# A change to a kernel

A Trainium2 kernel in Tile. Each change is traced through the code before it is run; then its result is given, and at the end why.

## The inputs

From the reference program:

~~~python
D_MODEL = 1024
BATCH = 1
SEQ = 256
DEPTH = 2
DEC_BATCH = 1
DEC_SEQ = 256
PAST_LEN = 128
N_META = 16
GRID_W = 64
BLOCK = 128
PAD = BLOCK - N_META
RET_HEADS = 4
RET_QK_DIM = 128
RET_V_DIM = 256
ATT_HEADS = 8
ATT_KV_HEADS = 2
ATT_HEAD_DIM = 128
D_FF = ((8 * D_MODEL + 3 * 256 - 1) // (3 * 256)) * 256
ROPE_BASE = 10000.0
NORM_EPS = 1e-6
RET_QK_W = RET_HEADS * RET_QK_DIM
RET_V_W = RET_HEADS * RET_V_DIM
ATT_Q_W = ATT_HEADS * ATT_HEAD_DIM
ATT_KV_W = ATT_KV_HEADS * ATT_HEAD_DIM
IN_SPLITS = (RET_QK_W, RET_QK_W, RET_V_W, RET_V_W, ATT_Q_W, ATT_KV_W, ATT_KV_W, D_MODEL, D_MODEL)
IN_WIDTH = RET_QK_W * 2 + RET_V_W * 2 + ATT_Q_W + ATT_KV_W * 2 + D_MODEL * 2
kernel_name = "hybrid_retention_gqa_encoder"
_drawn_inputs = setup_inputs
def setup_inputs(seed: int = 0) -> dict:
    key = jax.random.key(seed)
    ks = jax.random.split(key, 20)
    nrm = jax.random.normal
    base_decay = 5.0 + jnp.arange(RET_HEADS, dtype=jnp.float32)
    return {
        'x_prompt': nrm(ks[0], (BATCH, SEQ, D_MODEL), jnp.float32),
        'x_sample': nrm(ks[1], (DEC_BATCH, DEC_SEQ, D_MODEL), jnp.float32),
        'meta_tokens': nrm(ks[2], (N_META, D_MODEL), jnp.float32),
        'norm_mix': 1.0 + 0.02 * nrm(ks[3], (DEPTH, D_MODEL), jnp.float32),
        'w_in': nrm(ks[4], (DEPTH, D_MODEL, IN_WIDTH), jnp.float32) * D_MODEL ** -0.5,
        'ret_decay': base_decay[None, None, :] + 0.1 * nrm(ks[5], (DEPTH, 2, RET_HEADS), jnp.float32),
        'q_norm': 1.0 + 0.02 * nrm(ks[6], (DEPTH, ATT_HEAD_DIM), jnp.float32),
        'k_norm': 1.0 + 0.02 * nrm(ks[7], (DEPTH, ATT_HEAD_DIM), jnp.float32),
        'w_ret_o': nrm(ks[8], (DEPTH, RET_V_W, D_MODEL), jnp.float32) * RET_V_W ** -0.5,
        'w_att_o': nrm(ks[9], (DEPTH, ATT_Q_W, D_MODEL), jnp.float32) * ATT_Q_W ** -0.5,
        'w_out': nrm(ks[10], (DEPTH, D_MODEL, D_MODEL), jnp.float32) * D_MODEL ** -0.5,
        'norm_ffn': 1.0 + 0.02 * nrm(ks[11], (DEPTH, D_MODEL), jnp.float32),
        'w_ffn_in': nrm(ks[12], (DEPTH, D_MODEL, 2 * D_FF), jnp.float32) * D_MODEL ** -0.5,
        'w_ffn_out': nrm(ks[13], (DEPTH, D_FF, D_MODEL), jnp.float32) * D_FF ** -0.5,
        'norm_final': 1.0 + 0.02 * nrm(ks[14], (D_MODEL,), jnp.float32),
    }
def setup_inputs(seed=0):
    import zlib
    import numpy as np
    out = dict(_drawn_inputs(seed))
    spreads = {}
    factors = {'norm_mix': 2.756, 'q_norm': 8.0, 'k_norm': 8.0, 'norm_ffn': 2.759, 'norm_final': 2.874}
    for name, (base, spread) in spreads.items():
        noise = np.random.default_rng([zlib.crc32(name.encode()), seed]).standard_normal(out[name].shape)
        drawn = base * np.exp(spread * noise) if base else spread * noise
        out[name] = __import__('jax').numpy.asarray(drawn.astype(out[name].dtype))
    for name, factor in factors.items():
        out[name] = (out[name] * factor).astype(out[name].dtype)
    return out
~~~

## The kernel

This version passes the check below.

~~~python
import math
from contextlib import ExitStack
import numpy as np
import concourse.bass as bass
import concourse.tile as tile
from concourse import mybir
from concourse.masks import make_identity
F32 = mybir.dt.float32
F16 = mybir.dt.float16
I32 = mybir.dt.int32
F32R = mybir.dt.float32r
AF = mybir.ActivationFunctionType
ALU = mybir.AluOpType
AX = mybir.AxisListType
PSUM = bass.MemoryType.PSUM
DRAM = bass.MemoryType.DRAM
P = 128
D = 1024
KT = 8
S = 256
M = 16
N = S + M
DEPTH = 2
DFF = 2816
NF = DFF // P
EPS = 1e-6
QSC = 128.0 ** -0.5
GROUPS = ((0, 8), (8, 15), (15, 22))
DW = 16 + 128 + 272
BOTH, WARM, NSOLO = 2, 14, (4, 2)
NST, NK = 3, 4
NWK = ((8, 0, 5), (4, 2, 5))
NAO = ((2, 0, 2), (2, 2, 2), (2, 0, 2), (2, 2, 0))
NW, AHEAD, NTMP, NLIN = 4, 2, ((8, 0), (4, 4)), 3
DV, DS, DT, DO, DR, DN = 1, 3, 3, 2, 2, 1
FQ = (((2, 2), (2, 2), (2, 2), (1, 2), (1, 1), (1, 1), (1, 1), (1, 0)),
      ((4,), (4,), (4,), (4,), (4,), (2,), (2,), (2,)))
W_IN = {}
for _n, _c in (("rq", 4), ("rk", 4), ("rv", 8), ("rg", 8), ("aq", 8), ("ak", 2), ("av", 2), ("gr", 8), ("ga", 8)):
    W_IN[_n] = sum(c for _, c in W_IN.values())
    W_IN[_n] = (W_IN[_n], _c)
W_IN = {k: o for k, (o, _) in W_IN.items()}
NCST = (2 * DEPTH + 1) * KT + 2 * DEPTH + DEPTH * 8
KCH = ((16, 128, 0), (144, 128, 1))
def tables():
    f = np.float32
    lin = np.arange(64, dtype=f) * (f(1) / f(63))
    lin[-1] = 1
    ret_inv = np.power(10000.0, -lin.astype(np.float64)).astype(f)
    ax_inv = (10000.0 ** (-np.arange(32, dtype=np.float64) * 2.0 / 64)).astype(f)
    pos = np.arange(N, dtype=f)
    ra = (pos[:, None] * ret_inv[None, :]).astype(f)
    zeros = np.zeros(M, f)
    rows = np.concatenate([zeros, np.repeat(np.arange(S // 64, dtype=f), 64)])
    cols = np.concatenate([zeros, np.tile(np.arange(64, dtype=f), S // 64)])
    rowa = (rows[:, None] * ax_inv[None, :]).astype(f)
    cola = (cols[:, None] * ax_inv[None, :]).astype(f)
    def cs(a):
        a = a.astype(np.float64).T
        return np.cos(a).astype(f), np.sin(a).astype(f)
    c, s = cs(ra)
    tab = [np.concatenate([c, c]), np.concatenate([s, -s])]
    cr, sr = cs(rowa)
    cc, sc = cs(cola)
    tab += [np.concatenate([cr, cr, cc, cc]), np.concatenate([-sr, sr, -sc, sc])]
    rope = np.ascontiguousarray(np.stack(tab, axis=1))
    w = np.arange(DW, dtype=f)[None, :] - f(144) - np.arange(P, dtype=f)[:, None]
    rel = np.ascontiguousarray(np.stack([np.maximum(w, 0), np.maximum(-w, 0)], axis=1))
    return rope.astype(f), rel.astype(np.float16)
def hybrid_kernel(tc, ctx, a, y_dram):
    nc = tc.nc
    V, A, T, G = nc.vector, nc.scalar, nc.tensor, nc.gpsimd
    const = ctx.enter_context(tc.tile_pool(name="const", bufs=1))
    act = ctx.enter_context(tc.tile_pool(name="act", bufs=1))
    wts = ctx.enter_context(tc.tile_pool(name="wts", bufs=1))
    rows = ctx.enter_context(tc.tile_pool(name="rows", bufs=1))
    sml = ctx.enter_context(tc.tile_pool(name="sml", bufs=24))
    psl = ctx.enter_context(tc.tile_pool(name="psl", bufs=NLIN, space=PSUM))
    pss = ctx.enter_context(tc.tile_pool(name="pss", bufs=1, space=PSUM))
    psa = ctx.enter_context(tc.tile_pool(name="psa", bufs=6 - NLIN, space=PSUM))
    dpool = ctx.enter_context(tc.tile_pool(name="dpool", bufs=1, space=DRAM))
    def f32(t):
        return t.bitcast(F32)
    def lin(name="lin"):
        return psl.tile([P, 512], F32, tag="lin", name=name)
    def att(name="att"):
        return psa.tile([P, 512], F32, tag="att", name=name)
    def tmpt(name):
        return E["tmp"].tile([P, N], F32, tag="t", name=name, bufs=E["nt"][0])
    def small(name, w=1):
        return sml.tile([P, w], F32, tag="s", name=name)
    def grid(tag, dtype, pool=act, n=KT):
        t = pool.tile([P, n, 2, N], dtype, tag=tag, name=tag)
        return [t[:, :, 0], t[:, :, 1], t[:, :, :, M:]]
    def at(g, s, j, c0):
        return g[s][:, j] if s == BOTH else g[s][:, j, c0:]
    def of(ps, s, c0):
        return ps.rearrange("p (s n) -> p s n", s=2) if s == BOTH else ps[:, c0:N]
    def scratch(name, s, c0):
        if s == BOTH:
            return E["tmp"].tile([P, 2, S], F32, tag="t2", name=name, bufs=E["nt"][1])
        return tmpt(name)[:, c0:]
    def tab(i, s, c0, q=slice(None)):
        if s == BOTH:
            t = rope[q, i, M:].unsqueeze(1)
            return t.to_broadcast([t.shape[0], 2, S])
        return rope[q, i, c0:]
    E = {"h": grid("f", F32)}
    def open_tmp(l):
        if l:
            E["ct"].close()
        E["ct"], E["nt"] = ExitStack(), NTMP[l]
        E["tmp"] = E["ct"].enter_context(tc.tile_pool(name=f"tmp{l}", bufs=1))
    open_tmp(0)
    cst = const.tile([P, NCST], F32, name="cst")
    rope = const.tile([P, 4, N], F32, name="rope")
    nc.gpsimd.dma_start(cst, a["cst"])
    ident = const.tile([P, P], F32, name="ident")
    ones = const.tile([P, P], F32, name="ones")
    V.memset(ones, 1.0)
    make_identity(nc, ident)
    lnscb = const.tile([P, 1], F32, name="lnscb")
    V.memset(lnscb, math.log(QSC))
    ng = (2 * DEPTH + 1) * KT
    gains = cst[:, :ng].rearrange("p (g k) -> p g k", k=KT)
    qkg = cst[:, ng:ng + 2 * DEPTH]
    dec = cst[:, ng + 2 * DEPTH:]
    v80s = [const.tile([80, P], F32R, name=f"v80_{i}") for i in range(5)]
    p80s = [const.tile([80, N], F32R, name=f"p80_{i}") for i in range(2)]
    pm80s = [const.tile([80, 64], F32R, name=f"pm80_{i}") for i in range(2)]
    for t in v80s + p80s + pm80s:
        G.memset(f32(t), 0.0)
    turn = {"v": 0, "p": 0, "m": 0}
    def nxt(kind, ring):
        turn[kind] += 1
        return ring[(turn[kind] - 1) % len(ring)]
    lg = const.tile([P, DEPTH * 8], F32, name="lg")
    def decays():
        A.activation(lg, dec, AF.Exp, scale=-math.log(2.0))
        V.tensor_scalar(lg, lg, -1.0, 1.0, ALU.mult, ALU.add)
        A.activation(lg, lg, AF.Ln)
    def unit_ap(key):
        l, kind, j = key
        if kind == "ao":
            return a["w_att_o"][l, j], KT
        if kind == "ro":
            return a["w_ret_o"][l, j], KT
        if kind == "wo":
            return a["w_out"][l, j], KT
        if kind == "fa":
            return a["w_ffn_in"][l, j], KT
        if kind == "fu":
            return a["w_ffn_in"][l, NF + j], KT
        if kind[:2] == "fo":
            f0, f1 = GROUPS[int(kind[2:])]
            return a["w_ffn_out"][l, j][:, f0:f1], f1 - f0
        return a["w_in"][l, W_IN[kind] + j], KT
    wq, wready = [], {}
    def prefetch(n):
        while len(wready) < min(n, len(wq)):
            key = wq[len(wready)]
            ap, kt = unit_ap(key)
            wh = wts.tile([P, KT, P], F32R, tag="wh", name="wh", bufs=NW)
            wl = wts.tile([P, KT, P], F32R, tag="wl", name="wl", bufs=NW)
            for k in range(0, kt, NK):
                n = min(NK, kt - k)
                st = wts.tile([P, NK, P], F32, tag="st", name="wst", bufs=NST)
                nc.sync.dma_start(st[:, :n], ap[:, k:k + n])
                A.copy(wh[:, k:k + n], st[:, :n])
                V.tensor_tensor(wl[:, k:k + n], st[:, :n], f32(wh)[:, k:k + n], ALU.subtract)
            wready[key] = (wh, wl, kt)
    def mm(ps, key, hi, lo, s, c0):
        prefetch(wq.index(key) + 1 + AHEAD)
        wh, wl, kt = wready[key]
        out = of(ps, s, c0)
        for k in range(kt):
            T.matmul(out, wh[:, k], at(hi, s, k, c0), start=(k == 0), stop=False)
            T.matmul(out, wh[:, k], at(lo, s, k, c0), start=False, stop=False)
            T.matmul(out, wl[:, k], at(hi, s, k, c0), start=False, stop=(k == kt - 1))
    def split(dst_hi, dst_lo, src):
        A.copy(dst_hi, src)
        V.tensor_tensor(dst_lo, src, f32(dst_hi), ALU.subtract)
    def tanh(out, ps):
        A.activation(out, ps, AF.Tanh, scale=0.5)
    def mean_eps(x, ss, n):
        V.tensor_scalar(x, ss, 1.0 / n, EPS, ALU.mult, ALU.add)
    def rsqrt(ss, n, c=1.0, rows=P):
        x = small("rx", ss.shape[1])[:rows]
        mean_eps(x, ss, n)
        return newton(x, c)
    def newton(x, c):
        rows, m = x.shape
        r, w = (small(nm, m)[:rows] for nm in ("rr", "rw"))
        f = 0.375 * c
        V.tensor_scalar(r.bitcast(I32), x.bitcast(I32), -0.5, float(0x5F3759DF), ALU.mult, ALU.add)
        V.tensor_tensor(w, r, r, ALU.mult)
        V.scalar_tensor_tensor(w, w, -0.5 * f, x, ALU.mult, ALU.mult)
        V.scalar_tensor_tensor(r, w, 1.5 * f, r, ALU.add, ALU.mult)
        V.tensor_tensor(w, r, r, ALU.mult)
        V.scalar_tensor_tensor(w, w, 1.0 / (f * f), x, ALU.mult, ALU.mult)
        V.scalar_tensor_tensor(w, w, -10.0 / 3, w, ALU.add, ALU.mult)
        V.scalar_tensor_tensor(r, w, 5.0, r, ALU.add, ALU.mult)
        return r
    def colsum(sqs, c0, n, c=1.0, out=None):
        ps = att("css")
        for j, sq in enumerate(sqs):
            T.matmul(ps[:, c0:N], ones, sq, start=(j == 0), stop=(j == len(sqs) - 1))
        r = rows.tile([P, N], F32, tag="r", name="r", bufs=2) if out is None else out
        b = rows.tile([P, S + 32], F32, tag="rb", name="rb")
        nb = 8
        V.transpose(b[:, :S], ps[:, M:N])
        if c0 == 0:
            nb = 9
            V.transpose(b[:, S:], ps[:, :32])
        y = rsqrt(b[:, :nb * 32].rearrange("p (b j) -> p b j", j=32)[:, :, 0], n, c)
        if c0 == 0:
            V.transpose(r[:, :32], y[:, 8:9].to_broadcast([P, 32]))
        V.transpose(r[:, M:], y[:, :8].unsqueeze(2).to_broadcast([P, 8, 32]))
        return r
    acc = {}
    def norm_add(s, ht, c0, j):
        sq = scratch("sq", s, c0)
        A.activation(sq, ht, AF.Square)
        if j == 0:
            if s != 1:
                acc["t"] = rows.tile([P, 2, N], F32, tag="acc", name="acc")[:, :, c0:]
            if s != BOTH:
                acc[s] = [acc["t"][:, s]]
            else:
                acc[0], acc[1], acc[BOTH] = [acc["t"][:, 0]], [acc["t"][:, 1]], [acc["t"]]
            V.tensor_copy(acc[s][0], sq)
        elif j == KT - 1:
            acc[s].append(sq)
        else:
            V.tensor_tensor(acc[s][0], acc[s][0], sq, ALU.add)
    def norm_apply(s, gi, c0):
        r = colsum(acc.pop(s), c0, D)
        for k in range(KT):
            later(k // 2 if s else 0, norm_split, s, gi, c0, r, k)
        due(slot[0])
    def norm_split(s, gi, c0, r, k):
        t = tmpt("xn")[:, c0:]
        V.scalar_tensor_tensor(t, E["h"][s][:, k, c0:], gains[:, gi, k:k + 1], r[:, c0:], ALU.mult, ALU.mult)
        split(E["xh"][s][:, k, c0:], E["xl"][s][:, k, c0:], t)
    prog, steps, slot = [], [], [0]
    def later(d, f, *args):
        steps.append((slot[0] + d, f, args))
    def due(upto):
        while True:
            i = next((i for i, x in enumerate(steps) if x[0] <= upto), None)
            if i is None:
                return
            _, f, args = steps.pop(i)
            f(*args)
    def flush(kinds):
        while True:
            i = next((i for i, x in enumerate(steps) if x[1] in kinds), None)
            if i is None:
                return
            _, f, args = steps.pop(i)
            f(*args)
    def L(key, s, post):
        prog.append((key, s, post))
    def do(f, *args):
        prog.append((None, f, args))
    def layer(l):
        first = l == 0
        q0 = 0 if first else M
        st = {}
        def m0(s, c0=0):
            return M if first and s else c0
        def open_mixer():
            E["xh"], E["xl"] = grid("xh", F32R), grid("xl", F32R)
        def open_att():
            E["nqk"], E["nqk2"], E["nv"] = NWK[l]
            if not first:
                E["c1"].close()
                open_tmp(l)
            if not first:
                E["oh"], E["ol"] = grid("oh", F32R), grid("ol", F32R)
            E["sg"] = grid("f", F32)
            E["cm"], E["c1"] = ExitStack(), ExitStack()
            mpp = E["cm"].enter_context(tc.tile_pool(name=f"mp{l}", bufs=1))
            E["mp"] = grid("mp", F32, pool=mpp)
            E["wk"] = E["c1"].enter_context(tc.tile_pool(name=f"wka{l}", bufs=1))
            E["rel"] = E["wk"].tile([P, 2, DW], F16, name="rel")
            nc.sync.dma_start(E["rel"], a["rel"])
        def qkt(name):
            return E["wk"].tile([P, 2, N], F32R, tag="qk", name=name, bufs=E["nqk"])
        def qkt2(name):
            return E["wk"].tile([P, 2, 2, S], F32R, tag="qk2", name=name, bufs=E["nqk2"])
        def rope_ret(p, s, c0):
            t, u = scratch("rt", s, c0), scratch("ru", s, c0)
            V.tensor_tensor(t, p, tab(0, s, c0), ALU.mult)
            for a0, b0 in ((0, 64), (64, 0)):
                V.tensor_tensor(u[a0:a0 + 64], p[b0:b0 + 64], tab(1, s, c0, slice(b0, b0 + 64)), ALU.mult)
            V.tensor_tensor(t, t, u, ALU.add)
            return t
        def rope_ax(p, gi, s, c0):
            t, u = scratch("at", s, c0), scratch("au", s, c0)
            for a0, b0 in ((0, 32), (32, 0), (64, 96), (96, 64)):
                A.mul(u[a0:a0 + 32], p[b0:b0 + 32], qkg[b0:b0 + 32, gi:gi + 1])
            V.scalar_tensor_tensor(t, p, qkg[:, gi:gi + 1], tab(2, s, c0), ALU.mult, ALU.mult)
            V.tensor_tensor(u, u, tab(3, s, c0), ALU.mult)
            V.tensor_tensor(t, t, u, ALU.add)
            return t
        def ret_qk(ps, kind, hr, s, c0):
            t = rope_ret(of(ps, s, c0), s, c0)
            if s == BOTH:
                q = qkt2(kind)
                split(q[:, 0], q[:, 1], t)
                for i in range(2):
                    st[kind, i] = q[:, :, i]
                    later(DR + 2 * i, ret_s, i, hr)
                return
            q = qkt(kind)
            split(q[:, 0, c0:], q[:, 1, c0:], t)
            if first:
                if s:
                    A.copy(q[:, :, :M], f32(st[kind, "meta"])[:, :, :M])
                else:
                    st[kind, "meta"] = q
            st[kind, s] = q
            if kind == "rq":
                later(DR, ret_s, s, hr)
        def val1(ps, key):
            vt = tmpt("vt")
            c0 = m0(key[2])
            A.copy(vt[:, c0:], ps[:, c0:N])
            st["vt", key] = vt
            later(DV, val2, key)
        def val2(key):
            vt = st.pop(("vt", key))
            pt = att("vps")
            for c, w, i in KCH:
                T.transpose(pt[:, i * P:(i + 1) * P], vt[:, c:c + w], ident)
            v = E["wk"].tile([P, 2, 2, P], F32R, tag="v", name="v", bufs=E["nv"])
            split(v[:, 0], v[:, 1], pt[:, :2 * P].rearrange("p (c d) -> p c d", c=2))
            if first and key[2]:
                v80 = st.pop(("v80", key[:2]))
            else:
                T.transpose(pt[:M, 2 * P:3 * P], vt[:, :M], ident)
                v80 = nxt("v", v80s)
                mp = pt[:M, 2 * P:3 * P]
                A.copy(v80[0:16], mp)
                A.copy(v80[64:80], mp)
                V.tensor_tensor(v80[32:48], mp, f32(v80)[0:16], ALU.subtract)
                st["v80", key[:2]] = v80
            st["v", key] = (v, v80)
            if key[0] == "r" and key[1] % 2:
                later(DV, ret_o1, key[2], key[1] // 2)
        def pv(ps, v, v80, pt, p80, c0, c1, o=0):
            n = 0
            for i in range(2):
                for vi, pi in ((0, 0), (0, 1), (1, 0)):
                    T.matmul(ps[:, c0:c1], v[:, vi, i], pt[:, pi, i, c0 - o:c1 - o], start=(n == 0), stop=False)
                    n += 1
            T.matmul(ps[:, c0:c1], v80, p80[:, c0:c1], start=False, stop=True)
        def qk_mm(out, lq, c, w, r, r0, r1):
            T.matmul(out, lq[:, 0, c:c + w], r[:, 0, r0:r1], start=True, stop=False)
            T.matmul(out, lq[:, 0, c:c + w], r[:, 1, r0:r1], start=False, stop=False)
            T.matmul(out, lq[:, 1, c:c + w], r[:, 0, r0:r1], start=False, stop=True)
        def att_k1(ps, g, s):
            c0 = m0(s)
            sq = tmpt("ksq")
            A.activation(sq[:, c0:], ps[:, c0:N], AF.Square)
            st["k", g, s] = (rope_ax(ps[:, c0:N], 2 * l + 1, s, c0), sq)
            later(1, att_k2, g, s)
        def att_k2(g, s):
            c0 = m0(s)
            t, sq = st["k", g, s]
            r = colsum([sq[:, c0:]], c0, P)
            V.tensor_tensor(t, t, r[:, c0:], ALU.mult)
            k = qkt("k")
            split(k[:, 0, c0:], k[:, 1, c0:], t)
            if first and s:
                A.copy(k[:, :, :M], f32(st["k", g, 0])[:, :, :M])
            st["k", g, s] = k
        def att_q1(ps, s, hq):
            g, j = divmod(hq, 4)
            sq = scratch("qsq", s, M)
            A.activation(sq, of(ps, s, M), AF.Square)
            if s == BOTH:
                p = of(ps, s, M)
                st["sq", 0], st["sq", 1] = sq[:, 0], sq[:, 1]
                t = rope_ax(p, 2 * l, s, M)
                q = qkt2("q")
                split(q[:, 0], q[:, 1], t)
                for i in range(2):
                    st["q", i, hq] = q[:, :, i]
            else:
                st["sq", s] = sq
                c0 = m0(s, q0)
                t = rope_ax(ps[:, c0:N], 2 * l, s, c0)
                q = qkt("q")
                split(q[:, 0, M:], q[:, 1, M:], t[:, M - c0:])
                if c0 == 0:
                    if j == 0:
                        E["qm", g] = E["wk"].tile([P, 2, 64], F32R, tag="qm", name="qm", bufs=2)
                        E["sqm", g] = E["wk"].tile([P, 64], F32, tag="sqm", name="sqm")
                    qm, sqm = E["qm", g], E["sqm", g]
                    A.activation(sqm[:, j * M:(j + 1) * M], ps[:, :M], AF.Square)
                    split(qm[:, 0, j * M:(j + 1) * M], qm[:, 1, j * M:(j + 1) * M], t[:, :M])
                st["q", s, hq] = q[:, :, M:]
            if s:
                later(1, att_q2, hq, (st["sq", 0], st["sq", 1]))
                for s_ in range(2):
                    later(DS + 3 * s_, att_s, s_, hq)
                    if first and j == 3:
                        later(DS + 3 * s_ + 1, meta_s, s_, g)
        def att_q2(hq, sqs):
            ss = att("qss")
            for s in range(2):
                for i in range(2):
                    o = 4 * s + 2 * i
                    T.matmul(ss[:, o:o + 1], sqs[s][:, i * P:(i + 1) * P], ones[:, :1], start=True, stop=True)
            r = rsqrt(ss[:, :8].rearrange("p (a b) -> p a b", b=2)[:, :, 0], P, QSC)
            for s in range(2):
                st["qr", s, hq] = r[:, 2 * s:2 * s + 2]
        def softmax(sc, m, rows, r):
            mx, nb, sm, rs = (small(nm, m)[:rows] for nm in ("mx", "nb", "sm", "rs"))
            V.tensor_reduce(mx, sc, AX.X, ALU.max)
            V.scalar_tensor_tensor(nb, mx, -1.0, r, ALU.mult, ALU.mult)
            ps = []
            for i in range(m):
                p = tmpt("p")
                A.activation(p[:rows], sc[:, i], AF.Exp, scale=r[:, i:i + 1], bias=nb[:, i:i + 1],
                             accum_out=sm[:, i:i + 1])
                ps.append(p)
            V.reciprocal(rs, sm)
            for i in range(m):
                V.tensor_scalar(ps[i][:rows], ps[i][:rows], rs[:, i:i + 1], None, ALU.mult)
            return ps
        def att_s(s, hq):
            q, r = st.pop(("q", s, hq)), st.pop(("qr", s, hq))
            sc = pss.tile([P, 2, 512], F32, tag="sc", name="sc")
            for i in range(2):
                qk_mm(sc[:, i, :N], q, i * P, P, st["k", hq // 4, s], 0, N)
            st["p", s, hq] = softmax(sc[:, :, :N], 2, P, r)
            later(DT, att_t, s, hq)
        def att_t(s, hq):
            ps = st.pop(("p", s, hq))
            pt = E["wk"].tile([P, 2, 2, N - q0], F32R, tag="pt", name="pt", bufs=2)
            p80 = nxt("p", p80s)
            tp = att("ptp")
            for c, w, i in KCH:
                for j in range(2):
                    o = i * S + j * P
                    T.transpose(tp[:, o:o + P], ps[j][:, c:c + w], ident)
            split(pt[:, 0, :, M - q0:], pt[:, 1, :, M - q0:], tp.rearrange("p (c q) -> p c q", c=2))
            tp = att("ptm")
            for j in range(2):
                T.transpose(tp[:M, j * P:(j + 1) * P], ps[j][:, :M], ident)
            A.copy(p80[0:16, M:], tp[:M, :S])
            A.copy(p80[32:48, M:], tp[:M, :S])
            V.tensor_tensor(p80[64:80, M:], tp[:M, :S], f32(p80)[0:16, M:], ALU.subtract)
            st["pt", s, hq] = (pt, p80)
            later(DO, att_o, s, hq)
        def att_o(s, hq):
            pt, p80 = st.pop(("pt", s, hq))
            po = att("po")
            pv(po, *st["v", ("a", hq // 4, s)], pt, p80, M, N, q0)
            split(E["oh"][s][:, hq, M:], E["ol"][s][:, hq, M:], po[:, M:N])
        def meta_s(s, g):
            if s == 0:
                ss = att("mss")
                T.matmul(ss[:64, 0:1], E["sqm", g], ones[:, :1], start=True, stop=True)
                st["mr", g] = rsqrt(ss[:64, 0:1], P, QSC, rows=64)
            r = st["mr", g]
            sc = pss.tile([P, 2, 512], F32, tag="sc", name="msc")[:64, :1, :N]
            qk_mm(sc[:, 0], E["qm", g], 0, 64, st["k", g, s], 0, N)
            st["mp", s, g] = softmax(sc, 1, 64, r)[0]
            later(DT, meta_t, s, g)
        def meta_t(s, g):
            p = st.pop(("mp", s, g))
            tp = att("mtp")
            for c, w, i in KCH:
                T.transpose(tp[:, i * 64:(i + 1) * 64], p[:64, c:c + w], ident[:64, :64])
            T.transpose(tp[:M, 128:192], p[:64, :M], ident[:64, :64])
            ptm = E["wk"].tile([P, 2, 2, 64], F32R, tag="ptm", name="ptm", bufs=1)
            split(ptm[:, 0], ptm[:, 1], tp[:, :P].rearrange("p (c d) -> p c d", c=2))
            p80 = nxt("m", pm80s)
            A.copy(p80[0:16], tp[:M, 128:192])
            A.copy(p80[32:48], tp[:M, 128:192])
            V.tensor_tensor(p80[64:80], tp[:M, 128:192], f32(p80)[0:16], ALU.subtract)
            st["mpt", s, g] = (ptm, p80)
            later(DO, meta_o, s, g)
        def meta_o(s, g):
            ptm, p80 = st.pop(("mpt", s, g))
            po = att("mpo")
            pv(po, *st["v", ("a", g, s)], ptm, p80, 0, 64)
            for j in range(4):
                split(E["oh"][s][:, 4 * g + j, :M], E["ol"][s][:, 4 * g + j, :M], po[:, j * M:(j + 1) * M])
        def fin_rg(ps, s, j):
            c0 = m0(s, q0)
            p, t, u = of(ps, s, c0), scratch("gt", s, c0), at(E["sg"], s, j, c0)
            tanh(t, p)
            V.scalar_tensor_tensor(u, t, 1.0, p, ALU.add, ALU.mult)
            if first and s and j == KT - 1:
                G.tensor_copy(E["sg"][1][:, :, :M], E["sg"][0][:, :, :M])
        def fin_ga(ps, s, j):
            c0 = m0(s, q0)
            p = of(ps, s, c0)
            if ("r", s) in st:
                t = tmpt("gs")[:, c0:]
                V.tensor_tensor(t, p, st["r", s][:, c0:], ALU.mult)
                p = t
            tanh(at(E["mp"], s, j, c0), p)
            if first and s and j == KT - 1:
                G.tensor_copy(E["mp"][1][:, :, :M], E["mp"][0][:, :, :M])
        def fin_ao(ps, s, j):
            m = at(E["mp"], s, j, q0)
            V.scalar_tensor_tensor(m, m, 1.0, of(ps, s, q0), ALU.add, ALU.mult)
        def ret_d(hr):
            rel = E["rel"]
            dm = E["wk"].tile([P, DW], F32, tag="dm", name="dm")
            V.tensor_scalar(dm, rel[:, 1], lg[:, l * 8 + 4 + hr:l * 8 + 5 + hr], None, ALU.mult)
            V.scalar_tensor_tensor(dm, rel[:, 0], lg[:, l * 8 + hr:l * 8 + 1 + hr], dm, ALU.mult, ALU.add)
            A.activation(dm, dm, AF.Exp, bias=lnscb)
            st["dm", hr] = dm
        def ret_s(s, hr):
            q, k, dm = st.pop(("rq", s)), st.pop(("rk", s)), st["dm", hr]
            pt = E["wk"].tile([P, 2, 2, N - q0], F32R, tag="pt", name="rpt", bufs=2)
            p80 = nxt("p", p80s)
            for c, w, i in KCH:
                sc = att("rsc")
                qk_mm(sc[:, q0:N], k, c, w, q, 0, N - q0)
                t = tmpt("rs")
                b0 = 144 - c
                V.tensor_tensor(t[:, q0:], sc[:, q0:N], dm[:, b0 + q0:b0 + N], ALU.mult)
                split(pt[:, 0, i], pt[:, 1, i], t[:, q0:])
            sc = att("rsm")
            qk_mm(sc[:M, q0:N], k, 0, M, q, 0, N - q0)
            t = tmpt("rsmt")
            V.tensor_tensor(t[:M, q0:], sc[:M, q0:N], dm[:M, 144 + q0:144 + N], ALU.mult)
            A.copy(p80[0:16, q0:], t[:M, q0:])
            A.copy(p80[32:48, q0:], t[:M, q0:])
            V.tensor_tensor(p80[64:80, q0:], t[:M, q0:], f32(p80)[0:16, q0:], ALU.subtract)
            st["rpt", s] = (pt, p80)
        def ret_o1(s, hr):
            pt, p80 = st.pop(("rpt", s))
            sqs = []
            for i in range(2):
                po = att("rpo")
                pv(po, *st.pop(("v", ("r", 2 * hr + i, s))), pt, p80, q0, N, q0)
                g = E["sg"][s][:, 2 * hr + i, q0:]
                sqs.append(tmpt("rsq")[:, q0:])
                A.activation(sqs[i], po[:, q0:N], AF.Square)
                V.tensor_tensor(g, g, po[:, q0:N], ALU.mult)
            V.tensor_tensor(sqs[0], sqs[0], sqs[1], ALU.add)
            later(DN, ret_o2, s, hr, sqs[0])
        def ret_o2(s, hr, sq):
            r = colsum([sq], q0, 2 * P, 0.5)
            for i in range(2):
                g = E["sg"][s][:, 2 * hr + i, q0:]
                V.tensor_tensor(g, g, r[:, q0:], ALU.mult)
            if hr == 3:
                retg(s, hr)
        def open_o():
            E["oh"], E["ol"] = grid("oh", F32R), grid("ol", F32R)
        def retg(s, hr):
            j = 2 * hr
            split(E["oh"][s][:, j:j + 2, q0:], E["ol"][s][:, j:j + 2, q0:], E["sg"][s][:, j:j + 2, q0:])
        def close_ret():
            E["c1"].close()
            E["c1"] = E["cm"].enter_context(ExitStack())
            wk = E["c1"].enter_context(tc.tile_pool(name=f"wkm{l}", bufs=1))
            E["mh"], E["ml"] = grid("mh", F32R, pool=wk), grid("ml", F32R, pool=wk)
        def load_h():
            E["h"] = grid("f", F32)
            for s in range(2):
                if first:
                    nc.gpsimd.dma_start(E["h"][s], a["x"][s])
                else:
                    nc.gpsimd.dma_start(E["h"][s][:, :, M:], E["hd"][s])
        def fin_gr(ps, s, j):
            c0 = m0(s, q0)
            t = scratch("th", s, 0 if first else M)
            st["th", s, j] = t
            tanh(t if s == BOTH else t[:, c0 - N:], of(ps, s, c0))
            if first and s:
                G.tensor_copy(t[:, :M], st["th", 0, j][:, :M])
        def fin_ro(ps, s, j):
            t = st["th", s, j]
            V.scalar_tensor_tensor(t, t, 1.0, of(ps, s, q0), ALU.add, ALU.mult)
            V.tensor_tensor(t, t, at(E["mp"], s, j, q0), ALU.add)
            split(at(E["mh"], s, j, q0), at(E["ml"], s, j, q0), t)
        def fin_wo(ps, s, j):
            hh = at(E["h"], s, j, q0)
            V.scalar_tensor_tensor(hh, of(ps, s, q0), 0.5, hh, ALU.mult, ALU.add)
            norm_add(s, hh, q0, j)
            if j == KT - 1:
                if s == 0:
                    later(1, open_ffn)
                later(1, norm_apply, s, DEPTH + l, q0)
        def open_ffn():
            E["cm"].close()
            E["c1"] = ExitStack()
            E["wk"] = E["c1"].enter_context(tc.tile_pool(name=f"wkf{l}", bufs=1))
            E["xh"], E["xl"] = grid("xh", F32R), grid("xl", F32R)
        def open_group(gi):
            n = GROUPS[gi][1] - GROUPS[gi][0]
            pool, tg = ((act, "o"), (E["wk"], "g"))[gi % 2]
            E["g", gi] = grid(tg + "h", F32R, pool=pool, n=n), grid(tg + "l", F32R, pool=pool, n=n)
        def fin_fa(ps, s, f):
            st["fa", s, f] = ps
        def fin_fu(pu, s, f):
            gi = next(i for i, (f0, f1) in enumerate(GROUPS) if f0 <= f < f1)
            i = f - GROUPS[gi][0]
            pa = of(st.pop(("fa", s, f)), s, q0)
            t = scratch("ft", s, q0)
            tanh(t, pa)
            V.scalar_tensor_tensor(t, t, 1.0, pa, ALU.add, ALU.mult)
            V.tensor_tensor(t, t, of(pu, s, q0), ALU.mult)
            gh, gl = E["g", gi]
            split(at(gh, s, i, q0), at(gl, s, i, q0), t)
        def fin_fo(ps, s, j, last):
            hh = at(E["h"], s, j, q0)
            V.scalar_tensor_tensor(hh, of(ps, s, q0), 0.5, hh, ALU.mult, ALU.add)
            if last:
                norm_add(s, hh, q0, j)
            if last and j == KT - 1:
                if l == DEPTH - 1:
                    later(1, final, s)
                else:
                    if s == 0:
                        E["hd"] = dpool.tile([2, P, KT, S], F32, name="hd")
                        later(1, open_mixer)
                    nc.gpsimd.dma_start(E["hd"][s], E["h"][s][:, :, M:])
                    later(1, norm_apply, s, l + 1, 0)
                    if s == 1:
                        later(1, layers[l + 1])
        X = lambda: (E["xh"], E["xl"])
        O = lambda: (E["oh"], E["ol"])
        MM = lambda: (E["mh"], E["ml"])
        def U(kind, j, s, rhs, c0, post, *args, bank=lin):
            L((l, kind, j), s, (rhs, c0, post, args, bank))
        pair = (0, 1) if first else (BOTH,)
        fillers = []
        for kind, rhs, post in (("rg", X, fin_rg), ("ga", X, fin_ga), ("ao", O, fin_ao)):
            for j in range(KT):
                if kind == "ga" and j < NSOLO[l]:
                    continue
                for s in pair:
                    fillers.append((kind, j, s, rhs, q0 if kind == "ao" else m0(s, q0), post, s, j))
        def F(n):
            while n > 0 and fillers:
                f = fillers.pop(0)
                U(*f)
                n -= len(pair) % 2 + 1
        def open_first():
            open_mixer()
            E["uh"], E["ul"] = grid("oh", F32R), grid("ol", F32R)
            st["rt"] = rows.tile([P, 2, N], F32, tag="acc", name="r0")
        def x_split(s):
            c0, prev = m0(s), None
            for k in range(KT):
                h, g = E["h"][s][:, k, c0:], gains[:, l, k:k + 1]
                A.mul(E["uh"][s][:, k, c0:], h, g)
                V.scalar_tensor_tensor(E["ul"][s][:, k, c0:], h, g, f32(E["uh"][s])[:, k, c0:],
                                       ALU.mult, ALU.subtract)
        def x_scale(s):
            c0 = m0(s)
            sqs = []
            for k in range(KT):
                sq = tmpt("xsq")[:, c0:]
                A.activation(sq, E["h"][s][:, k, c0:], AF.Square)
                sqs.append(sq)
            st["r", s] = colsum(sqs, c0, D, out=st["rt"][:, s])
        def close_first():
            for s in range(2):
                del st["r", s]
            E["oh"], E["ol"] = grid("oh", F32R), grid("ol", F32R)
        layers[l] = open_att
        def KV(g):
            for s in range(2):
                U("ak", g, s, X, m0(s), att_k1, g, s)
            for s in range(2):
                U("av", g, s, X, m0(s), val1, ("a", g, s))
        def Q(hq):
            for s in pair:
                U("aq", hq, s, X, m0(s, q0), att_q1, s, hq)
                F(FQ[l][hq][s % 2])
        UX = lambda: (E["uh"], E["ul"])
        if first:
            do(open_first)
            do(x_split, 0)
            do(open_att)
            for s in range(2):
                for j in range(NSOLO[0]):
                    U("ga", j, s, UX, m0(s), lambda ps, *args: later(1, fin_ga, ps, *args), s, j)
                    if j == 0:
                        do(x_scale, s)
                        for k in range(KT):
                            do(lambda s=s, k=k: later(1 + k // 2, norm_split, s, l, m0(s), st["r", s], k))
                        if s == 0:
                            do(x_split, 1)
            do(later, 1, close_first)
            do(later, 8, decays)
            KV(0)
        else:
            for s in range(2):
                U("ak", 0, s, X, 0, att_k1, 0, s)
                U("ga", 0, s, X, q0, fin_ga, s, 0)
                U("av", 0, s, X, 0, val1, ("a", 0, s))
                U("ga", 1, s, X, q0, fin_ga, s, 1)
        for hq in range(8):
            if hq == 3:
                KV(1)
            Q(hq)
        while fillers and fillers[0][0] != "ao":
            F(1)
        do(ret_d, 0)
        def rv(j):
            for s in range(2):
                U("rv", j, s, X, m0(s), val1, ("r", j, s))
        for hr in range(4):
            for s in range(2):
                U("rk", hr, s, X, m0(s), ret_qk, "rk", hr, s, m0(s))
            if hr == 0:
                rv(0)
                do(flush, (att_s, att_t, att_o, meta_s, meta_t, meta_o))
            for s in pair:
                U("rq", hr, s, X, m0(s, q0), ret_qk, "rq", hr, s, m0(s, q0))
            F(NAO[hr][0])
            if hr < 3:
                do(ret_d, hr + 1)
            if hr:
                rv(2 * hr)
                F(NAO[hr][1])
                if hr == 3:
                    do(open_o)
                    for h in range(3):
                        for s in range(2):
                            do(later, 2 * h + s, retg, s, h)
            rv(2 * hr + 1)
            F(NAO[hr][2])
        for i in range(0, KT, 2):
            for s in pair:
                for j in (i, i + 1):
                    U("gr", j, s, X, m0(s, q0), fin_gr, s, j)
            if i == 0:
                do(due, 1 << 30)
                do(close_ret)
                do(load_h)
            for s in pair:
                for j in (i, i + 1):
                    U("ro", j, s, O, q0, fin_ro, s, j)
        def out(kind, rhs, post, *args):
            for js, ss in (((0, 1), pair), ((2, 3), pair), ((4, 5, 6, 7), range(2))):
                for s in ss:
                    for j in js:
                        U(kind, j, s, rhs, q0, post, s, j, *args)
        out("wo", MM, fin_wo)
        for gi, (f0, f1) in enumerate(GROUPS):
            do(open_group, gi)
            fs = list(range(f0, f1))
            blocks = [(fs[:2], range(2))] + [([f], pair) for f in fs[2:]] if gi == 0 else [([f], pair) for f in fs]
            for b, ss in blocks:
                for s in ss:
                    for f in b:
                        U("fa", f, s, X, q0, fin_fa, s, f)
                        U("fu", f, s, X, q0, fin_fu, s, f, bank=att)
            out(f"fo{gi}", (lambda gi: lambda: E["g", gi])(gi), fin_fo, gi == 2)
    def final(s):
        r = colsum(acc.pop(s), M, D)
        for k in range(0, KT, 2):
            later(k // 2 if s == 0 else 0, final_out, s, k, r)
    def final_out(s, k, r):
        for i in (k, k + 1):
            y = E["h"][s][:, i, M:]
            V.scalar_tensor_tensor(y, y, gains[:, 2 * DEPTH, i:i + 1], r[:, M:], ALU.mult, ALU.mult)
        q = nc.sync if k % 4 else nc.scalar
        q.dma_start(y_dram[s, :, k:k + 2], E["h"][s][:, k:k + 2, M:])
    layers = {}
    for l in range(DEPTH):
        layer(l)
    do(due, 1 << 30)
    do(lambda: (E["c1"].close(), E["ct"].close()))
    for op in prog:
        if op[0] is not None and op[0] not in wq:
            wq.append(op[0])
    ps = att("warm")
    for i in range(WARM):
        T.matmul(ps[:, :P], ones, ones, start=True, stop=True)
    prefetch(1)
    for k in range(0, KT, 2):
        nc.sync.dma_start(E["h"][0][:, k:k + 2], a["x"][0, :, k:k + 2])
    prefetch(2)
    nc.sync.dma_start(rope, a["rope"])
    for k in range(0, KT, 4):
        nc.sync.dma_start(E["h"][1][:, k:k + 4], a["x"][1, :, k:k + 4])
    for key, f, rest in prog:
        if key is None:
            f(*rest)
        else:
            rhs, c0, post, args, bank = rest
            hi, lo = rhs()
            ps = bank(key[1])
            mm(ps, key, hi, lo, f, c0)
            slot[0] += 2 if f == BOTH else 1
            post(ps, *args)
            due(slot[0])
    due(1 << 30)
def kernel(**inputs):
    import concourse.bacc as bacc
    from concourse.bass_utils import run_bass_kernel_spmd
    v = {k: np.asarray(x) for k, x in inputs.items()}
    def units(w):
        l, k, n = w.shape
        return np.ascontiguousarray(w.reshape(l, k // P, P, n // P, P).transpose(0, 3, 2, 1, 4))
    def cols(g):
        return g.reshape(-1, KT, P).transpose(2, 0, 1)
    rope, rel = tables()
    x = np.stack([np.concatenate([v["meta_tokens"], v[n][0]]) for n in ("x_prompt", "x_sample")])
    host = {
        "x": x.reshape(2, N, KT, P).transpose(0, 3, 2, 1),
        "cst": np.concatenate([
            np.concatenate([cols(v["norm_mix"]), cols(v["norm_ffn"]), cols(v["norm_final"])], axis=1).reshape(P, -1),
            np.stack([v["q_norm"], v["k_norm"]], axis=1).reshape(2 * DEPTH, P).T,
            np.broadcast_to(v["ret_decay"].reshape(1, DEPTH * 8), (P, DEPTH * 8))], axis=1),
        "rope": rope,
        "rel": rel,
    }
    for name in ("w_in", "w_ret_o", "w_att_o", "w_out", "w_ffn_in", "w_ffn_out"):
        host[name] = units(v[name])
    nc = bacc.Bacc("TRN2", target_bir_lowering=False, num_devices=1)
    arrays, aps = {}, {}
    for name, arr in host.items():
        arrays["in_" + name] = np.ascontiguousarray(arr)
        aps[name] = nc.dram_tensor("in_" + name, arr.shape, mybir.dt.from_np(arr.dtype), kind="ExternalInput").ap()
    y_dram = nc.dram_tensor("out_y", (2, P, KT, S), F32, kind="ExternalOutput").ap()
    with tile.TileContext(nc) as tc, ExitStack() as ctx:
        hybrid_kernel(tc, ctx, aps, y_dram)
    r = run_bass_kernel_spmd(nc, [arrays], core_ids=[0])
    y = r.results[0]["out_y"].transpose(0, 3, 2, 1).reshape(2, S, D)
    return np.ascontiguousarray(y[0:1]), np.ascontiguousarray(y[1:2])
~~~

## The check

Each version is built for the chip and then run in the instruction-level simulator with its race detector on. The run must end, and the outputs must be finite and agree with the reference within bounds. A version can fail by a data race, a semaphore race, a deadlock, NaN or inf, wrong values, a read of memory that it has not written, or a refusal by the build. The simulator fills memory that was never written with NaN and refuses most reads of bytes that still belong to an earlier tile. Tile gives a tile its slot at its first write; tiles of one tag take their slots in the order in which the code first writes them, while other ready work may be reordered; a deadlock over slots is found when the kernel is built.

## Change 1, to the kernel above

~~~diff
--- before.py
+++ after.py
@@ -27,14 +27,14 @@
 QSC = 128.0 ** -0.5
 GROUPS = ((0, 8), (8, 15), (15, 22))
 DW = 16 + 128 + 272
-BOTH, WARM, NSOLO = 2, 14, (4, 2)
+BOTH, WARM, NSOLO = 2, 14, 4
 NST, NK = 3, 4
-NWK = ((8, 0, 5), (4, 2, 5))
+NWK = ((7, 0, 5), (4, 2, 4))
 NAO = ((2, 0, 2), (2, 2, 2), (2, 0, 2), (2, 2, 0))
 NW, AHEAD, NTMP, NLIN = 4, 2, ((8, 0), (4, 4)), 3
 DV, DS, DT, DO, DR, DN = 1, 3, 3, 2, 2, 1
 FQ = (((2, 2), (2, 2), (2, 2), (1, 2), (1, 1), (1, 1), (1, 1), (1, 0)),
-      ((4,), (4,), (4,), (4,), (4,), (2,), (2,), (2,)))
+      ((4,), (4,), (4,), (2,), (2,), (2,), (2,), (2,)))
 W_IN = {}
 for _n, _c in (("rq", 4), ("rk", 4), ("rv", 8), ("rg", 8), ("aq", 8), ("ak", 2), ("av", 2), ("gr", 8), ("ga", 8)):
     W_IN[_n] = sum(c for _, c in W_IN.values())
@@ -233,14 +233,22 @@
             acc[s].append(sq)
         else:
             V.tensor_tensor(acc[s][0], acc[s][0], sq, ALU.add)
-    def norm_apply(s, gi, c0):
-        r = colsum(acc.pop(s), c0, D)
-        for k in range(KT):
-            later(k // 2 if s else 0, norm_split, s, gi, c0, r, k)
-        due(slot[0])
-    def norm_split(s, gi, c0, r, k):
+    def u_split(s, k, gi, c0):
+        h, uh, g = at(E["h"], s, k, c0), at(E["uh"], s, k, c0), gains[:, gi, k:k + 1]
+        A.mul(uh, h, g)
+        V.scalar_tensor_tensor(at(E["ul"], s, k, c0), h, g, f32(uh), ALU.mult, ALU.subtract)
+    def norm_scale(s, sqs, c0):
+        if s == 0:
+            rt = rows.tile([P, 2, N], F32, tag="rn", name="rn")
+            E["r"] = [rt[:, 0], rt[:, 1], rt[:, :, M:]]
+        colsum(sqs, c0, D, out=E["r"][s])
+    def scale(s, c0):
+        return E["r"][s] if s == BOTH else E["r"][s][:, c0:]
+    def open_u(tag):
+        E["uh"], E["ul"] = grid(tag + "h", F32R), grid(tag + "l", F32R)
+    def norm_split(s, gi, c0, k):
         t = tmpt("xn")[:, c0:]
-        V.scalar_tensor_tensor(t, E["h"][s][:, k, c0:], gains[:, gi, k:k + 1], r[:, c0:], ALU.mult, ALU.mult)
+        V.scalar_tensor_tensor(t, E["h"][s][:, k, c0:], gains[:, gi, k:k + 1], E["r"][s][:, c0:], ALU.mult, ALU.mult)
         split(E["xh"][s][:, k, c0:], E["xl"][s][:, k, c0:], t)
     prog, steps, slot = [], [], [0]
     def later(d, f, *args):
@@ -269,15 +277,13 @@
         st = {}
         def m0(s, c0=0):
             return M if first and s else c0
-        def open_mixer():
-            E["xh"], E["xl"] = grid("xh", F32R), grid("xl", F32R)
+        tx, to = (("x", "o"), ("o", "x"))[l]
         def open_att():
             E["nqk"], E["nqk2"], E["nv"] = NWK[l]
             if not first:
                 E["c1"].close()
                 open_tmp(l)
-            if not first:
-                E["oh"], E["ol"] = grid("oh", F32R), grid("ol", F32R)
+            E["xh"], E["xl"] = grid(tx + "h", F32R), grid(tx + "l", F32R)
             E["sg"] = grid("f", F32)
             E["cm"], E["c1"] = ExitStack(), ExitStack()
             mpp = E["cm"].enter_context(tc.tile_pool(name=f"mp{l}", bufs=1))
@@ -501,9 +507,9 @@
         def fin_ga(ps, s, j):
             c0 = m0(s, q0)
             p = of(ps, s, c0)
-            if ("r", s) in st:
+            if E["scaled"]:
                 t = tmpt("gs")[:, c0:]
-                V.tensor_tensor(t, p, st["r", s][:, c0:], ALU.mult)
+                V.tensor_tensor(t, p, E["r"][s][:, c0:], ALU.mult)
                 p = t
             tanh(at(E["mp"], s, j, c0), p)
             if first and s and j == KT - 1:
@@ -557,7 +563,7 @@
             if hr == 3:
                 retg(s, hr)
         def open_o():
-            E["oh"], E["ol"] = grid("oh", F32R), grid("ol", F32R)
+            E["oh"], E["ol"] = grid(to + "h", F32R), grid(to + "l", F32R)
         def retg(s, hr):
             j = 2 * hr
             split(E["oh"][s][:, j:j + 2, q0:], E["ol"][s][:, j:j + 2, q0:], E["sg"][s][:, j:j + 2, q0:])
@@ -588,48 +594,47 @@
         def fin_wo(ps, s, j):
             hh = at(E["h"], s, j, q0)
             V.scalar_tensor_tensor(hh, of(ps, s, q0), 0.5, hh, ALU.mult, ALU.add)
+            u_split(s, j, DEPTH + l, q0)
             norm_add(s, hh, q0, j)
             if j == KT - 1:
-                if s == 0:
-                    later(1, open_ffn)
-                later(1, norm_apply, s, DEPTH + l, q0)
+                later(1, norm_scale, s, acc.pop(s), q0)
         def open_ffn():
             E["cm"].close()
             E["c1"] = ExitStack()
             E["wk"] = E["c1"].enter_context(tc.tile_pool(name=f"wkf{l}", bufs=1))
-            E["xh"], E["xl"] = grid("xh", F32R), grid("xl", F32R)
         def open_group(gi):
             n = GROUPS[gi][1] - GROUPS[gi][0]
             pool, tg = ((act, "o"), (E["wk"], "g"))[gi % 2]
             E["g", gi] = grid(tg + "h", F32R, pool=pool, n=n), grid(tg + "l", F32R, pool=pool, n=n)
         def fin_fa(ps, s, f):
-            st["fa", s, f] = ps
+            st["fa", s, f] = t = scratch("fa", s, q0)
+            V.tensor_tensor(t, of(ps, s, q0), scale(s, q0), ALU.mult)
         def fin_fu(pu, s, f):
             gi = next(i for i, (f0, f1) in enumerate(GROUPS) if f0 <= f < f1)
             i = f - GROUPS[gi][0]
-            pa = of(st.pop(("fa", s, f)), s, q0)
-            t = scratch("ft", s, q0)
-            tanh(t, pa)
-            V.scalar_tensor_tensor(t, t, 1.0, pa, ALU.add, ALU.mult)
+            ta, t = st.pop(("fa", s, f)), scratch("ft", s, q0)
+            tanh(t, ta)
+            V.scalar_tensor_tensor(t, t, 1.0, ta, ALU.add, ALU.mult)
+            V.tensor_tensor(t, t, scale(s, q0), ALU.mult)
             V.tensor_tensor(t, t, of(pu, s, q0), ALU.mult)
             gh, gl = E["g", gi]
             split(at(gh, s, i, q0), at(gl, s, i, q0), t)
         def fin_fo(ps, s, j, last):
             hh = at(E["h"], s, j, q0)
             V.scalar_tensor_tensor(hh, of(ps, s, q0), 0.5, hh, ALU.mult, ALU.add)
-            if last:
-                norm_add(s, hh, q0, j)
-            if last and j == KT - 1:
+            if not last:
+                return
+            if l < DEPTH - 1:
+                u_split(s, j, l + 1, q0)
+            norm_add(s, hh, q0, j)
+            if j == KT - 1:
                 if l == DEPTH - 1:
                     later(1, final, s)
-                else:
-                    if s == 0:
-                        E["hd"] = dpool.tile([2, P, KT, S], F32, name="hd")
-                        later(1, open_mixer)
-                    nc.gpsimd.dma_start(E["hd"][s], E["h"][s][:, :, M:])
-                    later(1, norm_apply, s, l + 1, 0)
-                    if s == 1:
-                        later(1, layers[l + 1])
+                    return
+                if s == 0:
+                    E["hd"] = dpool.tile([2, P, KT, S], F32, name="hd")
+                nc.gpsimd.dma_start(E["hd"][s], E["h"][s][:, :, M:])
+                later(1, norm_scale, s, acc.pop(s), q0)
         X = lambda: (E["xh"], E["xl"])
         O = lambda: (E["oh"], E["ol"])
         MM = lambda: (E["mh"], E["ml"])
@@ -639,7 +644,7 @@
         fillers = []
         for kind, rhs, post in (("rg", X, fin_rg), ("ga", X, fin_ga), ("ao", O, fin_ao)):
             for j in range(KT):
-                if kind == "ga" and j < NSOLO[l]:
+                if kind == "ga" and j < NSOLO:
                     continue
                 for s in pair:
                     fillers.append((kind, j, s, rhs, q0 if kind == "ao" else m0(s, q0), post, s, j))
@@ -649,16 +654,8 @@
                 U(*f)
                 n -= len(pair) % 2 + 1
         def open_first():
-            open_mixer()
-            E["uh"], E["ul"] = grid("oh", F32R), grid("ol", F32R)
-            st["rt"] = rows.tile([P, 2, N], F32, tag="acc", name="r0")
-        def x_split(s):
-            c0, prev = m0(s), None
-            for k in range(KT):
-                h, g = E["h"][s][:, k, c0:], gains[:, l, k:k + 1]
-                A.mul(E["uh"][s][:, k, c0:], h, g)
-                V.scalar_tensor_tensor(E["ul"][s][:, k, c0:], h, g, f32(E["uh"][s])[:, k, c0:],
-                                       ALU.mult, ALU.subtract)
+            E["scaled"] = True
+            open_att()
         def x_scale(s):
             c0 = m0(s)
             sqs = []
@@ -666,12 +663,10 @@
                 sq = tmpt("xsq")[:, c0:]
                 A.activation(sq, E["h"][s][:, k, c0:], AF.Square)
                 sqs.append(sq)
-            st["r", s] = colsum(sqs, c0, D, out=st["rt"][:, s])
+            norm_scale(s, sqs, c0)
         def close_first():
-            for s in range(2):
-                del st["r", s]
-            E["oh"], E["ol"] = grid("oh", F32R), grid("ol", F32R)
-        layers[l] = open_att
+            E["scaled"] = False
+            open_o()
         def KV(g):
             for s in range(2):
                 U("ak", g, s, X, m0(s), att_k1, g, s)
@@ -683,27 +678,25 @@
                 F(FQ[l][hq][s % 2])
         UX = lambda: (E["uh"], E["ul"])
         if first:
-            do(open_first)
-            do(x_split, 0)
-            do(open_att)
-            for s in range(2):
-                for j in range(NSOLO[0]):
-                    U("ga", j, s, UX, m0(s), lambda ps, *args: later(1, fin_ga, ps, *args), s, j)
-                    if j == 0:
-                        do(x_scale, s)
+            do(open_u, to)
+            for k in range(KT):
+                do(u_split, 0, k, l, 0)
+        do(open_first)
+        for s in range(2):
+            for j in range(NSOLO):
+                U("ga", j, s, UX, m0(s, q0), lambda ps, *args: later(first, fin_ga, ps, *args), s, j)
+                if first and j == 0:
+                    do(x_scale, s)
+                    if s == 0:
                         for k in range(KT):
-                            do(lambda s=s, k=k: later(1 + k // 2, norm_split, s, l, m0(s), st["r", s], k))
-                        if s == 0:
-                            do(x_split, 1)
-            do(later, 1, close_first)
+                            do(u_split, 1, k, l, M)
+                if j == 0:
+                    for k in range(KT):
+                        do(later, 1 + k // 2, norm_split, s, l, m0(s), k)
+        do(later, 1, close_first)
+        if first:
             do(later, 8, decays)
-            KV(0)
-        else:
-            for s in range(2):
-                U("ak", 0, s, X, 0, att_k1, 0, s)
-                U("ga", 0, s, X, q0, fin_ga, s, 0)
-                U("av", 0, s, X, 0, val1, ("a", 0, s))
-                U("ga", 1, s, X, q0, fin_ga, s, 1)
+        KV(0)
         for hq in range(8):
             if hq == 3:
                 KV(1)
@@ -751,7 +744,9 @@
                 for s in ss:
                     for j in js:
                         U(kind, j, s, rhs, q0, post, s, j, *args)
+        do(open_u, "x")
         out("wo", MM, fin_wo)
+        do(open_ffn)
         for gi, (f0, f1) in enumerate(GROUPS):
             do(open_group, gi)
             fs = list(range(f0, f1))
@@ -759,8 +754,10 @@
             for b, ss in blocks:
                 for s in ss:
                     for f in b:
-                        U("fa", f, s, X, q0, fin_fa, s, f)
-                        U("fu", f, s, X, q0, fin_fu, s, f, bank=att)
+                        U("fa", f, s, UX, q0, fin_fa, s, f)
+                        U("fu", f, s, UX, q0, fin_fu, s, f, bank=att)
+            if gi == 2:
+                do(open_u, "x")
             out(f"fo{gi}", (lambda gi: lambda: E["g", gi])(gi), fin_fo, gi == 2)
     def final(s):
         r = colsum(acc.pop(s), M, D)
@@ -772,7 +769,6 @@
             V.scalar_tensor_tensor(y, y, gains[:, 2 * DEPTH, i:i + 1], r[:, M:], ALU.mult, ALU.mult)
         q = nc.sync if k % 4 else nc.scalar
         q.dma_start(y_dram[s, :, k:k + 2], E["h"][s][:, k:k + 2, M:])
-    layers = {}
     for l in range(DEPTH):
         layer(l)
     do(due, 1 << 30)
~~~

### Trace

1. Hunks in order.
 - Constants: `NSOLO` 4 for both layers, `NWK` to (7,0,5) and (4,2,4), `FQ[1]` lowered.
 - `norm_apply` goes; `u_split`, `norm_scale` (new `rows` tag "rn"), `scale` and `open_u` come; `norm_split` reads `E["r"]`.
 - `open_att` opens the x grids under `tx`; `open_o` uses `to`; the tags swap in layer 1.
 - `fin_ga` tests `E["scaled"]`.
 - `fin_wo` and the last `fin_fo` call `u_split`, and `norm_scale` is queued with `later(1)`.
 - `fin_fa` evacuates PSUM into scratch "fa"; `fin_fu` multiplies by the scale.
 - Both layers start with solo `ga` units on `UX`, then `KV(0)`; `layers` is removed; `open_ffn` runs as a `do`; `open_u("x")` comes before wo and before fo2.

2. Space. Sums in bytes per partition.
 - const: 256+4352+512+512+32+2560+2176+512+64 = 10976. act: 5×17408 = 87040. wts: 16384+16384+6144 = 38912. rows: 2176+1152+2176+2176 = 7680. sml: 24×64 = 1536. Together 146144.
 - Layer 0 mixer: tmp 8704, mp 17408, wka 1664+7×2176+5×2048+8704+1664+1024+256+1024 = 39808. Total 212064.
 - Layer 1 mixer: tmp 12544, mp 17408, wka 1664+8704+8192+8192+8192+1664 = 36608. Total 212704.
 - The skill page on SBUF leaves about 208 KiB. Both fit, layer 1 by about 100 bytes.

3. Does `FQ[1]` pull an `ao` filler early? Layer 1 has rg 8 and ga 4 as BOTH units, each counted as 2, so 24. `FQ[1]` sums to 22, and the `while` drains the rest. Layer 0 is unchanged.

4. First trip, layer 0. `open_u("o")`, then `u_split(0,k,0,0)`, then `open_first`. The `ga` units of s=0 take slots 1–4, those of s=1 slots 5–8. `x_scale(0)` runs after slot 1 and creates rn before the splits due at 2–5. Splits of s=1 fall at 6–9. `ak` s=0 is slot 9, and `ak` s=1 at slot 10 follows `due(9)`. The last `fin_ga` (due 9) was appended before `close_first` (due 9), and `due` takes list order, so `scaled` is still True for it.

5. Tag order of x and o. Layer 0: u on "o", X on "x", then two `open_o` grids on "o". `open_u("x")` comes after the last gr unit. Groups 0 and 2 use "o". The second `open_u("x")` follows every fa/fu of group 2, so its first write has only earlier readers to wait for. Layer 1: X on "o" is first written after fo2 has read group 2; O on "x" is first written by `att_o`, after the eight solo units. `open_u("x")` at wo comes after every ro unit. No first write precedes a needed read in code order. In layer 1 the last `open_u` makes tiles that are never written or read, so no slot is requested.

6. Tag "f": `sg` opens while `E["h"]` is still read by `norm_split`. Layer 1's splits finish within nine slots of fo2's end, and `fin_rg` first writes in `Q(0)`, after `KV(0)`. Closed.

7. Now layer 0 to layer 1. The last fo2 unit (s=1, j=7) appends `sq`, pops acc and queues `norm_scale(1)` for the next slot. The next program entry is `open_first`, whose `open_tmp(1)` runs `E["ct"].close()`. So `sq`, a tile of tmp0, is read by `colsum` after its pool has closed. Is this a fault?
 - Order: the next unit is ga j=0 s=0, whose matmuls use u, weights and "lin" only. Then `due` runs `norm_scale(1)` first (appended first), then `fin_ga`, whose "gs" is the first write in tmp1.
 - A tile's release depends on all its accessors, generated after tracing, so a write over those bytes waits for the colsum matmul.
 - tmp1, mp1 and wka1 stack upward: `rel` starts at 12544+17408 = 29952 past tmp0's base, beyond tmp0's 8704 bytes, so its DMA does not land on `sq`.
 - The matmul needs att PSUM, `rb`, sml and rn, none in the new pools, so no cycle.
 - A refusal at build? The earlier `later(1, open_ffn)` closed `cm`, holding `mh`/`ml`, after s=1 j=4, while units j=5..7 still read them. Reads through a closed pool therefore build. Some risk stays.

8. rn has one slot. rn2 (wo, layer 0) follows every reader of rn1; rn3 follows all `fin_fa`/`fin_fu`. `norm_scale(1)` after wo runs in the slot of fa f0 s=0, whose post needs only `E["r"][0]`; fa of s=1 comes four units later. Layer 1 wo writes columns 16 on, and `scale(BOTH)` reads `[:, :, M:]`. Layer 0 fo2 writes from column 0, which layer 1's splits read. All columns written.

9. Slots for "t" in layer 1, four. `KV(0)` now runs ak s=0 then ak s=1: ksq0, at0, then ksq1, at1, au1 want five. au1 waits for ksq0, released by the colsum of `att_k2(0)`, which allocates no "t" and depends on nothing of s=1. Ready work may pass the stalled write, so no cycle.

10. v with four slots in layer 1: the four attention tiles fill them. rv(0) needs two, freed by `att_o` of hq 3 long before. rv(1) needs g1's, freed by the `flush` before it. rv(2) needs hr 0's, freed by both `ret_o1` calls, which run before the rk units of hr 1 end. qk in layer 0 with seven: four k tiles leave three for q, whose readers `att_s` come in order: per head two q, read 3 and 6 slots later.
 - `Q` for hq 0 spreads over 6 slots (two aq, four fillers); late heads with one filler each take 4 slots. q0 lives from a to about a+5, q1 similar, so up to three or four are live; `att_s` needs no later q, so a stalled q write only delays. In the rk phase old k slots are freed by `att_s` and, in layer 0, `meta_s`, none of which needs rk. The meta k used by `A.copy` is read early. Closed.

11. Weights: four solo units with s outside need four live wh; `NW` is 4, and prefetched fifth and sixth units wait for s=1 matmuls that need no new weight.

12. Operands and values. `u_split` is `A.mul` with a [P,1] gain and one vector op on SBUF. `fin_fa` and `fin_fu` have one PSUM input each. Since r is per column, W(g·h)·r equals W(g·h·r); ta carries r, and u gets its own r, so silu(a)·u holds with 0.5 in `fin_fo`. Gains index l+1 and DEPTH+l are right.

13. Weighing: no fault follows from the lines. The riskiest access is the read of `sq` after tmp0 closes; `fin_ga` being the first writer of tmp1 after that read, with releases waiting on all accessors, closes it. The forecast is a pass, with doubt left on that close and on about 100 bytes of room.

Verdict before the run: it passes the check (chance of passing: 76 in 100).

### Result

The version passed the check.

## Why change 1 passed

A near version read memory that it had not written, or went out of bounds:

~~~text
RuntimeError: Attempt to read data for sbuf tensor xh_196 (id: 40) accessed memory that's uninitialized
~~~

From that version to this one:

~~~diff
--- before.py
+++ after.py
@@ -691,5 +691,5 @@
                         for k in range(KT):
                             do(u_split, 1, k, l, M)
-                if j == s:
+                if j == 0:
                     for k in range(KT):
                         do(later, 1 + k // 2, norm_split, s, l, m0(s), k)
~~~

The tightest place is the start of `KV(0)`, which reads X for s=1. In layer 0 the four solo `ga` units of s=0 take slots 1 to 4 and those of s=1 slots 5 to 8, because `NSOLO` is 4. `if j == 0:` queues the s=1 splits right after slot 5, so `later, 1 + k // 2` makes them due at 6, 6, 7, 7, 8, 8, 9, 9. The `ak` unit of s=0 is slot 9 and its `due(slot[0])` traces the last two. Only then is the `ak` unit of s=1, slot 10, traced by `mm`, so all eight columns k are written first.

With `if j == s:` the s=1 splits are queued after slot 6 and fall due at 7 to 10. The k = 6 and 7 splits then wait for `due(10)`, which runs after that unit's `mm` has already read `at(hi, s, k, c0)` for them. The message names `xh_196`; the reader is likely this matmul, since layer 0 keeps X under the tag "xh" and layer 1 under "oh". The deciding rule comes from the code: the main loop calls `mm` before `due`, and Tile cannot order a read after a write traced later. The uninitialized read comes from the message.

On a chip. No chip run of this version is shown, and a pass in the simulator leaves that open.

The trace in hindsight. The forecast was right. Step 4 decided it: "Splits of s=1 fall at 6–9" and "`ak` s=1 at slot 10 follows `due(9)`" are the exact margin that the near version loses.

One step is false in a detail. Step 9 says "au1 waits for ksq0", but `rope_ax` writes `u` by `A.mul` before it writes `t`, so au1 is first written before at1, and the fifth tile is at1. The step's close still holds.

The space sums recount to 212064 and 212704 bytes, the second leaving about 100. The pass settles both open doubts of step 13 for build and simulator: the read of `sq` after tmp0 closes, and the small room in layer 1. No step rested on left-out lines; step 10's "three or four" live q tiles was an estimate.

To carry over. When producers are queued by slot and run after each unit's matmuls, compare the last due slot with the first slot of the first unit that reads all the pieces; the due slot must be strictly smaller, unless a `flush` or a `due` over the whole queue runs them before that unit.
